# A change to a kernel

A Trainium2 kernel in raw Bass. Each change is traced through the code before it is run; then its result is given, and at the end why.

## The inputs

From the reference program:

~~~python
D_MODEL = 2048
BATCH = 1
SEQ = 256
DEPTH = 1
GRID_W = 64
CTX_LEN = 256
EPS = 1e-6
F32 = jnp.float32
SSD_D_INNER = 2048
SSD_HEADDIM = 64
SSD_HEADS = SSD_D_INNER // SSD_HEADDIM
SSD_GROUPS = 4
SSD_STATE = 128
SSD_CHUNK = 128
SSD_CONV = 5
SSD_GN = SSD_GROUPS * SSD_STATE
SSD_XBC = SSD_D_INNER + 2 * SSD_GN
HY_WIDTH = 2048
HY_ORDER = 2
HY_SHORT = 3
HY_EMB = 33
HY_BANDS = (HY_EMB - 1) // 2
HY_FILTER_HIDDEN = 64
HY_DECAY_TARGET = 1e-2
HY_FAST_DECAY_PCT = 0.3
HY_SLOW_DECAY_PCT = 1.5
N_BRANCH = 2
COL_Z = 0
COL_XBC = COL_Z + SSD_D_INNER
COL_DT = COL_XBC + SSD_XBC
COL_HY = COL_DT + 2 * SSD_HEADS
COL_GATE = COL_HY + (HY_ORDER + 1) * HY_WIDTH
IN_COLS = COL_GATE + N_BRANCH * D_MODEL
MOE_GROUPS = 4
MOE_PER_GROUP = 4
MOE_EXPERTS = MOE_GROUPS * MOE_PER_GROUP
MOE_HIDDEN = 512
MOE_TOPK = 2
kernel_name = 'hybrid_ssd_hyena_hmoe_dit_block'
~~~

The reference program's inputs, by name, type and shape:

~~~text
x: float32 [1, 256, 2048]
c: float32 [1, 2048]
ctx: float32 [1, 256, 2048]
c_ctx: float32 [2048]
ada_w: float32 [1, 2048, 12288]
ada_b: float32 [1, 12288]
norm1_g: float32 [1, 2048]
w_in: float32 [1, 2048, 15424]
ssd_conv_w: float32 [1, 5, 3072]
ssd_conv_b: float32 [1, 3072]
ssd_dt_bias: float32 [1, 2, 32]
ssd_a_log: float32 [1, 2, 32]
ssd_d: float32 [1, 32]
ssd_norm_g: float32 [1, 2048]
w_ssd_out: float32 [1, 2048, 2048]
hy_conv_w: float32 [1, 3, 6144]
hy_conv_b: float32 [1, 6144]
hy_f_w1: float32 [1, 33, 64]
hy_f_b1: float32 [1, 64]
hy_f_freq1: float32 [1, 64]
hy_f_w2: float32 [1, 64, 64]
hy_f_b2: float32 [1, 64]
hy_f_freq2: float32 [1, 64]
hy_f_w3: float32 [1, 64, 8192]
hy_bias: float32 [1, 2, 2048]
w_hy_out: float32 [1, 2048, 2048]
gate_b: float32 [1, 4096]
w_o: float32 [1, 2048, 2048]
norm2_g: float32 [1, 2048]
moe_w_rg: float32 [1, 2048, 4]
moe_b_rg: float32 [1, 4]
moe_w_re: float32 [1, 2048, 16]
moe_b_re: float32 [1, 16]
moe_w_gate: float32 [1, 16, 2048, 512]
moe_w_up: float32 [1, 16, 2048, 512]
moe_w_down: float32 [1, 16, 512, 2048]
final_g: float32 [2048]
~~~

## The kernel

This version passes the check below. Parts that the changes do not touch are left out, as marked.

~~~python
import math
from contextlib import ExitStack
import numpy as np
import concourse.bass as bass
from concourse import mybir
F32 = mybir.dt.float32
F32R = mybir.dt.float32r
ACT = mybir.ActivationFunctionType
ALU = mybir.AluOpType
AX_X = mybir.AxisListType.X
ds = bass.ds
P = 128
D = 2048
L = 256
KT = D // P
# ... lines 16 to 32 left out
SUB = 1024
RAW, HL = 8, 4
# ... lines 35 to 42 left out
VEC_AT, _n = {}, 0
for _name, _rows in VEC_ROWS:
    VEC_AT[_name] = _n
# ... lines 46 to 68 left out
    at = L / 2 - 0.5 - n
# ... lines 70 to 83 left out
        self.sem, self.base, self.i, self.per, self.local = sem, 0, None, 0, 0
# ... lines 85 to 88 left out
    def at(self, back=0):
# ... lines 90 to 94 left out
        self.base, self.local, self.i, self.per = self.base + self.local - start * per, 0, i, per
    def leave(self, end):
        assert self.local == self.per, (self.local, self.per)
        self.base, self.local, self.i = self.base + end * self.per, 0, None
# ... lines 99 to 102 left out
class Stream:
    def __init__(self, k, sem):
        self.k, self.done = k, 0
        self.full = [sem(f"raw_full{s}") for s in range(RAW)]
        self.w_used, self.hi_ready, self.lo_ready = sem("w_used"), sem("hi_ready"), sem("lo_ready")
        self.base = 0
# ... lines 109 to 114 left out
    def load(self, sp, j, src):
        sp.dma_start(self.slot(j, src.shape[1]), src).then_inc(self.full[j % RAW], 16)
    def wait_full(self, eng, i, per, j):
        eng.wait_ge(self.full[j % RAW], i * (16 * per // RAW) + 16 * (self.done // RAW + j // RAW + 1))
    def feed(self, sp, iters, per, src, used, following, start=0):
        base = self.base if used is self.lo_ready else 0
# ... lines 121 to 135 left out
    def split_hi(self, act, i, per, j):
        self.wait_full(act, i, per, j)
        act.wait_ge(self.w_used, i * per + (j + 1 + self.base))
        act.activation(self.k.w_hi[:, j % HL, :], self.k.raw[:, j % RAW, :], ACT.Copy).then_inc(self.hi_ready, 1)
    def split_lo(self, dve, i, per, j):
        dve.wait_ge(self.hi_ready, i * per + (j + 1 + self.base))
        dve.tensor_tensor(self.k.w_lo[:, j % HL, :], self.k.raw[:, j % RAW, :],
                          self.k.w_hi[:, j % HL, :].bitcast(F32), ALU.subtract).then_inc(self.lo_ready, 1)
# ... lines 144 to 147 left out
def build(nc, io, consts):
    ctx = ExitStack()
    with ctx:
        k = Box()
        addr = [(nc.sbuf_base + 63) // 64 * 64]
        end = nc.sbuf_usable_end
        def place(name, shape, dt=F32, at=None):
            size = -(-4 * int(np.prod(shape[1:])) // 32) * 32
            where = addr[0] if at is None else at
            t = nc.alloc_sbuf_tensor_at(name, list(shape), dt, offset=where)
            assert where + size <= end, (name, where + size - end)
            if at is None:
                addr[0] += size
            k.where[name] = (where, where + size)
            return t
        def after(name):
            return k.where[name][1]
        def sem(name):
            return ctx.enter_context(nc.semaphore(name))
        def sems(phase, *names):
            return [sem(f"{phase}_{n}") for n in names]
        k.where = {}
        k.own = Steps(sem("dve_own"))
        k.psum = [ctx.enter_context(nc.psum_tensor(f"bank{b}", [P, 512], F32)) for b in range(8)]
        k.raw = place("raw", [P, RAW, SUB])
        k.w_hi = place("w_hi", [P, HL, SUB], F32R)
        k.w_lo = place("w_lo", [P, HL, SUB], F32R)
        h_both = place("h", [P, 2, 2, KT, L], F32R)
        k.h_hi, k.h_lo = h_both[:, 0], h_both[:, 1]
        for part, name in enumerate(("h_hi", "h_lo")):
            start = k.where["h"][0] + part * 4 * 2 * KT * L
            k.where[name] = (start, start + 4 * 2 * KT * L)
        k.tri = place("tri", [P, 6, P])
        k.ident, k.upper, k.lower, k.below, k.above, k.ones = (k.tri[:, n, :] for n in range(6))
        k.vcol = place("vcol", [P, VEC_SLOTS * P])
        k.modc = place("modc", [P, 2, KT, 2])
# ... lines 184 to 189 stand in the diff
            c = VEC_AT[name] + tile
            return k.vcol[:, c:c + 1] if of is None else k.vcol[of, c:c + 1]
        ada_w = wview(io["ada_w"][0])
        w_in = wview(io["w_in"][0])
        def ada_src(i, j):
            return ada_w[:, j // 2:j // 2 + 1, ds(i * D + (j % 2) * SUB, SUB)]
        def ada_strips(pe, bank, j, w):
# ... lines 197 to 221 left out
        full = place("p1_full", [P, 4, 512], at=k.where["p1_toks"][0])
# ... lines 223 to 263 left out
        with nc.Block() as block:
# ... lines 265 to 417 left out
            def _(act):
                own = Steps(s.act)
                def slab_high(m):
                    n = place1[PROJ, m, 0]
                    act.wait_ge(st.full[n % RAW], 16 * (n // RAW + 1))
                    act.wait_ge(st.w_used, m + 1)
                    act.activation(k.w_hi[:, m % HL, :], k.raw[:, n % RAW, :], ACT.Copy).then_inc(st.hi_ready, 1)
# ... lines 425 to 431 left out
                act.wait_ge(s.cols, 3)
# ... lines 433 to 438 stand in the diff
                        act.wait_ge(s.in_ctx, 16)
# ... lines 440 to 446 left out
                act.activation(wdt_s[:, :, 0:64], wdt[:], ACT.Copy).then_inc(s.cact, 1)
                for kt in range(KT):
                    act.wait_ge(s.tokT, kt + 1)
                    act.activation(xt[:, :, kt, :], k.psum[kt % 4][:].rearrange("p (v n) -> p v n", v=2),
                                   ACT.Copy).then_inc(s.xt, 1)
# ... lines 452 to 465 left out
            def _(dve):
# ... lines 467 to 472 left out
                dve.tensor_copy(k.vcol[:, 0:2 * KT], k.psum[4][:, 0:2 * KT]).then_inc(s.cols, 1)
                def slab_low(m):
                    n = place1[PROJ, m, 0]
                    dve.wait_ge(st.hi_ready, m + 1)
                    dve.tensor_tensor(k.w_lo[:, m % HL, :], k.raw[:, n % RAW, :], k.w_hi[:, m % HL, :].bitcast(F32),
                                      ALU.subtract).then_inc(st.lo_ready, 1)
# ... lines 479 to 570 left out
        gacc = place("p2_gacc", [P, 2, 512], at=k.where["ct"][0])
        grow = place("p2_grow", [P, 512], at=k.where["p2_dtx"][0])
        ada_rows = nc.dram_tensor("ada_rows", (1, 4 * D), F32, kind="Internal").ap()
        k.ada_rows = ada_rows[0]
        BESIDE = 2
# ... lines 576 to 579 left out
        def beside_src(n):
# ... lines 581 to 583 left out
            return ada_w[:, 2 * j:2 * j + 2, 2 * D + 512 * i:2 * D + 512 * (i + 1)]
        def beside_full(eng, i, pos):
            eng.wait_ge(st.full[pos % RAW], i * 32 + 16 * (st.done // RAW - 1 + pos // RAW))
# ... lines 587 to 593 stand in the diff
            @block.sync
            def _(sp):
                sp.dma_start(bc[:, 0:2, :], io["ssd_dt_bias"].rearrange("a b h -> a (b h)")[0]
                             .partition_broadcast(P).rearrange("p (b h) -> p b h", b=2)).then_inc(s.bc, 16)
                sp.dma_start(bc[:, 2:4, :], io["ssd_a_log"].rearrange("a b h -> a (b h)")[0]
                             .partition_broadcast(P).rearrange("p (b h) -> p b h", b=2)).then_inc(s.bc, 16)
                sp.dma_start(bc[:, 4, :], io["ssd_d"][0].partition_broadcast(P)).then_inc(s.bc, 16)
                for n in range(RAW, len(order2) + RAW):
                    kind, i, j = order2[n - RAW]
# ... lines 603 to 609 stand in the diff
                pool.memset(pad[:], 0.0).then_inc(s.zeroed, 1)
                pool.tensor_tensor(halves[:], k.ident[:, 0:64], k.ident[:, 64:P], ALU.add).then_inc(s.zeroed, 1)
# ... lines 612 to 618 stand in the diff
                        pool.wait_ge(s.gbias, 16 * m)
# ... lines 620 to 626 stand in the diff
                start_sum(2)
                store_sum(0)
# ... lines 629 to 631 left out
                pool.wait_ge(k.ada_stored, 64)
            @block.tensor
            def _(pe):
# ... lines 635 to 666 left out
                def project(i, p, both, between):
                    pe.wait_ge(s.padded, i * 4 + 2 * p + 2)
                    n = 512 if both else L
                    for q in range(4):
                        j = 4 * p + q
                        pe.wait_ge(st.lo_ready, i * 8 + j + 1 + st.base)
# ... lines 673 to 679 left out
                        mm.then_inc(st.w_used, 1)
# ... lines 681 to 693 left out
                def second_turn():
                    pe.wait_ge(s.exps, 1)
# ... lines 696 to 704 stand in the diff
                        turn(i - 1, 1)
                    if beside:
                        beside_sum(i - 1)
# ... lines 708 to 720 stand in the diff
                act.sem_inc(s.padded, 4)
                act.sem_inc(s.silud, 2)
                act.wait_ge(s.zeroed, 1)
                def copy_out(i, p, both):
                    act.wait_ge(st.w_used, i * 8 + 4 * p + 4 + HL + st.base)
# ... lines 726 to 754 left out
                def decay_exps():
# ... lines 756 to 758 left out
                    act.activation(ex[:, 4:6, :], ex[:, 4:6, :], ACT.Exp).then_inc(s.exps, 1)
                def split(i, j):
                    beside_full(act, i, 2 * j)
# ... lines 762 to 771 stand in the diff
                    for j in (1, 2):
# ... lines 773 to 783 left out
                act.wait_ge(st.w_used, 8 + HL)
# ... lines 785 to 804 left out
            def _(dve):
# ... lines 806 to 864 left out
                def decay_rest():
# ... lines 866 to 871 left out
                    dve.wait_ge(s.exps, 1)
                    own.own(dve, dve.tensor_tensor(ex[:, 2:6, :], ex[:, 2:6, :], dtr[:], ALU.mult))
                def split(i, j):
                    dve.wait_ge(st.hi_ready, i * 8 + (j + 1 + st.base))
                    dve.tensor_tensor(k.w_lo[:, j % HL, :], k.raw[:, 2 * j % RAW, :],
                                      k.w_hi[:, j % HL, :].bitcast(F32), ALU.subtract).then_inc(st.lo_ready, 1)
                def beside(i, j):
                    m = i - BESIDE
                    pos = 2 * j + 1
                    beside_full(dve, i, pos)
                    if j == 0:
                        dve.wait_ge(s.gbias, 16 * (m + 1))
                    w = st.slot(pos, 2)
# ... lines 885 to 893 stand in the diff
                        beside(i, j)
                    tokens(i - 1, 0)
                    conv(i - 1, 1, True)
                    for j in range(4, 8):
                        split(i, j)
                        beside(i, j)
# ... lines 900 to 938 left out
        arow = place("p3_arow", [P, 512], at=hi0 + 3 * 4 * SUB)
        brow = place("p3_brow", [P, 512], at=after("p3_arow"))
        assert after("p3_brow") <= after("w_hi")
        s = Box()
        (s.ada_used, s.ada_row, s.ada_made, s.staged, s.cb, s.xw, s.states, s.hin, s.yoff, s.spans, s.spans_b,
         s.between, s.dec, s.mix, s.ydiag, s.ydone) = sems(
# ... lines 945 to 951 stand in the diff
                for n in range(RAW, 32 * VECTORS + RAW):
                    sp.wait_ge(s.ada_used, n - RAW + 1)
                    st.load(sp, n, ada_src(3 + n // 32, n % 32) if n < 32 * VECTORS else z_src(0, n - 32 * VECTORS))
            @block.gpsimd
            def _(pool):
# ... lines 957 to 959 left out
                for g in range(VECTORS):
                    pool.dma_start(brow[0:P:32, :], ada_b[:, ds((g + 1) * D, D)].rearrange("a (n c) -> (a n) c", n=4)
                                   ).then_inc(k.ada_stored, 16)
                    pool.wait_ge(k.ada_stored, 64 + g * 32 + 16)
# ... lines 964 to 966 left out
                    pool.dma_start(ada_rows[:, ds((g + 1) * D, D)].rearrange("a (n c) -> (a n) c", n=4), arow[0:P:32, :]
                                   ).then_inc(k.ada_stored, 16)
                    pool.wait_ge(k.ada_stored, 64 + g * 32 + 32)
                    pool.sem_inc(s.ada_made, 1)
            @block.tensor
            def _(pe):
                for g in range(GROUPS):
                    def ada(first, end):
                        for j in range(2 * first, 2 * end):
                            n = PER_PASS * g + j
                            if n % 32 == 0:
# ... lines 978 to 996 stand in the diff
                        pe.wait_ge(s.spans, g * 4 + z + 1)
# ... lines 998 to 1014 left out
                    def carried():
                        pe.wait_ge(s.hin, g + 1)
# ... lines 1017 to 1040 stand in the diff
                def vector_row(v):
                    act.wait_ge(s.ada_used, 32 * v + 32)
                    act.wait_ge(s.ada_made, 2 * v + 2)
                    act.activation(arow[:], k.psum[0][:], ACT.Copy).then_inc(s.ada_row, 1)
                for g in range(GROUPS):
                    act.wait_ge(s.ydone, g + 1)
                    act.activation(bgt[:], k.xbc_act[:, ds(g, 1), 0:L].rearrange("p a n -> p (a n)"), ACT.Copy)
                    act.activation(cgt[:], k.ct[:, ds(g, 1), :].rearrange("p a n -> p (a n)"),
                                   ACT.Copy).then_inc(s.staged, 1)
# ... lines 1050 to 1057 left out
                    def decays(z):
                        act.wait_ge(s.between, g * 4 + z + 1)
                        if z >= 2:
                            act.wait_ge(s.mix, g * 4 + z - 1)
                        act.activation(dec[:, z % 2, :, :].rearrange("p h n -> p (h n)"), k.psum[6 + z % 2][:],
# ... lines 1063 to 1080 stand in the diff
                dve.sem_inc(s.ydone, 1)
                def heads(table, n, col, g):
# ... lines 1083 to 1085 left out
                with dve.Fori(0, GROUPS) as g:
# ... lines 1087 to 1155 left out
                        dve.wait_ge(s.ydiag, g * 4 + 2 * c + 2)
                        own.inc(dve.tensor_tensor(y, y, k.psum[5 - 4 * c][:], ALU.add))
# ... lines 1158 to 1164 stand in the diff
        gz = place("p4_gz", [P, TT, GC], at=low)
# ... lines 1166 to 1168 left out
        k.merged = place("merged", [P, KT, L], at=cl)
        z = Box()
        (z.gate, z.yz, z.sq, z.ms, z.root, z.scaled, z.turned, z.full, z.hi, z.lo, z.sig, z.kept, z.kept0) = sems(
# ... lines 1172 to 1199 left out
        hyo_src = gate_out_src(1, wview(io["w_hy_out"][0]))
# ... lines 1201 to 1227 left out
        with nc.Block() as block:
# ... lines 1229 to 1281 left out
            def _(pe):
# ... lines 1283 to 1338 left out
                def project(b):
# ... lines 1340 to 1343 left out
                    for q in range(4):
                        j = HY0 + 4 * b + q
                        pe.wait_ge(st.lo_ready, j + 1 + st.base)
                        for c in range(2):
                            bank = k.psum[2 * (b % 2) + c]
# ... lines 1349 to 1722 left out
        def wo_src(i, j):
            return row_src(w_o, 0, 512, i, j)
        WO0, MOE0 = 64, 96
# ... lines 1726 to 1748 left out
        lt = place("lt", [P, KT, P], F32R, at=after("mt_hi"))
# ... lines 1750 to 1782 left out
        (s.gated, s.merged, s.in_b, s.in_c, s.in_g, s.hi9, s.lo9, s.read, s.xd) = sems(
            "p7", "gated", "merged", "in_b", "in_c", "in_g", "hi9", "lo9", "read", "xd")
        (s.in_r, s.norm, s.h2, s.turned, s.xt, s.wrs, s.ones_mm, s.raw, s.diag, s.full, s.hi, s.lo,
         s.made, s.ract, s.first, s.picks, s.picked, s.gx, s.lt_hi, s.lt_lo, s.turnp) = sems(
            "p10", "in_r", "norm", "h2", "turned", "xt", "wrs", "ones_mm", "raw", "diag", "full", "hi",
            "lo", "made", "ract", "first", "picks", "picked", "gx", "lt_hi", "lt_lo", "turnp")
        (s.silud, s.hid, s.hidt, s.hidt_hi, s.hidt_lo, s.summed, s.lread, s.spread,
         s.added, s.lhi, s.gfold, s.gs, s.hsm) = sems(
            "p11", "silud", "hid", "hidt", "hidt_hi", "hidt_lo", "summed", "lread",
            "spread", "added", "lhi", "gfold", "gs", "hsm")
        s.ready, s.stored = sems("p12", "ready", "stored")
# ... lines 1794 to 1799 stand in the diff
            return (e % 2, e // 2) if e < BOTH else (e // PER, e % PER)
# ... lines 1801 to 1823 left out
        place_of = {slab: n for n, slab in enumerate(order)}
        def gate_slab(e, q):
            return MOE0 + place_of[GATE, e, q]
        def up_slab(e, q):
# ... lines 1828 to 1834 stand in the diff
            kind, e, q = order[n - MOE0]
            g, m = who(e)
            if kind == DOWN:
                a = w_down[:, ds(base[g] + m, 1)][:, :, 2 * (q % 2):2 * (q % 2) + 2, (q // 2) * 512:(q // 2 + 1) * 512]
            else:
                a = (w_up if kind == UP else w_gate)[:, ds(base[g] + m, 1)][:, :, 2 * q:2 * q + 2, :]
            return a.rearrange("p e k f -> p (e k) f")
# ... lines 1842 to 1850 stand in the diff
                    if n == gate_slab(1, 0):
                        sp.wait_ge(s.first, 2)
# ... lines 1853 to 1859 stand in the diff
                            sp.wait_ge(s.ready, 4 + h + 1)
                        else:
                            sp.wait_ge(s.norm, 19 + h + 1)
                        cols = slice(h * SUB, (h + 1) * SUB)
                        sp.dma_start(io["out"][0, t * P:(t + 1) * P, cols], k.x[:, t, cols]).then_inc(s.stored, 16)
                sp.wait_ge(s.stored, 16 * 4)
            @block.gpsimd
            def _(pool):
                for n, src in enumerate((k.ada_rows[D:2 * D], k.ada_rows[2 * D:3 * D], io["norm2_g"][0])):
                    pool.dma_start(rows8[n * KT:(n + 1) * KT, :], src.rearrange("(r m) -> r m", m=P)).then_inc(s.in_c, 16)
                pool.dma_start(wr[:, :, 0:MG], wview(io["moe_w_rg"][0])).then_inc(s.in_c, 16)
                pool.dma_start(wr[:, :, MG:], wview(io["moe_w_re"][0])).then_inc(s.in_c, 16)
                pool.dma_start(br[:, 0:MG], io["moe_b_rg"][0].partition_broadcast(P)).then_inc(s.in_c, 16)
                pool.dma_start(br[:, MG:], io["moe_b_re"][0].partition_broadcast(P)).then_inc(s.in_c, 16)
                pool.dma_start(slots[:], consts["slots"]).then_inc(s.in_r, 16)
                pool.dma_start(k.above, consts["tri"][:, 4, :]).then_inc(s.in_r, 16)
                for m in range(4):
                    pool.memset(rpri[:, m:m + 1], float(m + 1))
# ... lines 1878 to 1886 stand in the diff
                pool.dma_start(fin[:], io["final_g"][0].partition_broadcast(P)).then_inc(s.in_r, 16)
                pool.wait_ge(s.in_r, 48)
                for n in range(4):
                    cols = slice(n * 512, (n + 1) * 512)
                    pool.wait_ge(s.h2, 2 * n + 2)
                    pool.tensor_tensor(k.macc[:, 1, cols], k.x[:, 1, cols], fin[:, cols], ALU.mult).then_inc(s.made, 1)
            @block.tensor
            def _(pe):
                for n in range(WO0):
# ... lines 1896 to 1898 left out
                    if j == 4 and i:
                        pe.wait_ge(s.merged, i)
                    pe.wait_ge(st.lo_ready, n + 1 + st.base)
# ... lines 1902 to 1909 left out
                    mm.then_inc(st.w_used, 1)
# ... lines 1911 to 1930 left out
                def logits(i):
                    pe.wait_ge(s.xt, i + 1)
                    for c in range(4):
                        kt = 4 * i + c
                        for t in range(TT):
# ... lines 1936 to 1943 stand in the diff
                    pe.wait_ge(s.lo9, j + 1)
                    for kk in range(2):
                        kt = 2 * j + kk
                        for t in range(TT):
                            tok = slice(t * P, (t + 1) * P)
                            mm = mm3(pe, k.psum[4 + 2 * (i % 2) + t][:], (in_hi[:, kt, tok], in_lo[:, kt, tok]),
                                     (st.hi(n, 2)[:, kk, :], st.lo(n, 2)[:, kk, :]), kt == 0, kt == KT - 1)
                    mm.then_inc(st.w_used, 1)
# ... lines 1952 to 1957 stand in the diff
                pe.wait_ge(s.diag, 1)
                pe.wait_ge(s.read, 4)
                for t in range(TT):
                    mm = pe.matmul(k.psum[4][:, t * P:(t + 1) * P], k.ones, diag[:, t, :], start=True, stop=True)
# ... lines 1962 to 1969 left out
                pe.matmul(tot[:, 72:76], k.ones, r[:, 1, 16:20], start=False, stop=True).then_inc(s.raw, 1)
# ... lines 1971 to 2027 left out
                def down(e, j):
                    n, slab = j // 2, down_slab(e, j)
# ... lines 2030 to 2057 left out
                def spread(q, n):
                    pe.wait_ge(s.lread, 4 * q + n + 1)
                    for t in range(TT):
# ... lines 2061 to 2067 left out
                        bank = spread_bank(q, n, t)
# ... lines 2069 to 2115 left out
            def _(act):
                def in_highs(i):
# ... lines 2118 to 2124 stand in the diff
                        if i:
                            act.wait_ge(s.merged, i)
                        for c in range(2):
                            bias = VEC_AT["gate_b"] + KT + 2 * i + c
                            ins = act.activation(g7[:, c, :], k.psum[c][:, 0:L], ACT.Sigmoid,
                                                 bias=k.vcol[:, bias:bias + 1])
# ... lines 2131 to 2140 left out
                def keep_xt(i):
                    act.wait_ge(s.turned, i + 2)
                    for c in range(2):
                        ins = act.activation(xt8[:, 4 * i + 2 * c:4 * i + 2 * c + 2, :].rearrange("p a n -> p (a n)"),
                                             k.psum[c][:], ACT.Copy)
# ... lines 2146 to 2154 stand in the diff
                        keep_xt(i - 1)
                squares_of(3)
# ... lines 2157 to 2161 left out
                def token_highs(kt):
                    act.wait_ge(s.full, kt + 1)
                    act.activation(k.ys_hi[:, kt, :], xs[:, kt % 3, :], ACT.Identity, bias=cc[:, kt:kt + 1]).then_inc(s.hi, 1)
                def picked_highs(kt):
# ... lines 2166 to 2173 left out
                    act.activation(lt[:, kt, 0:SM], gx[:, kt % 2, MID:MID + SM], ACT.Copy).then_inc(s.lt_hi, 1)
# ... lines 2175 to 2177 left out
                def silu(e):
                    act.wait_ge(st.w_used, gate_slab(e, 7) + 1 + HL + st.base)
# ... lines 2180 to 2184 left out
                def silu_folded(e):
# ... lines 2186 to 2188 left out
                    act.activation(gs[:].rearrange("p f n -> p (f n)"), k.psum[1][:, 0:4 * SM], ACT.Silu).then_inc(s.gs, 1)
                def hidden_hi(e):
                    if e:
                        act.wait_ge(st.w_used, down_slab(e - 1, 7) + 1 + HL + st.base)
                    if little(e):
                        act.wait_ge(s.hsm, e // 2 + 1)
                        act.activation(hidt_hi[:, :, 0:SM], gs[:], ACT.Copy).then_inc(s.hidt_hi, 1)
# ... lines 2196 to 2201 left out
                def light_highs(q):
                    if q:
                        act.wait_ge(s.spread, 8 * q)
                    for n in range(4):
                        cols = slice(n * 512, (n + 1) * 512)
                        if q == LIGHT - 1:
                            act.wait_ge(s.ready, n + 1)
                            act.activation(lout_hi[:, cols], lout[:, cols], ACT.Copy).then_inc(s.lhi, 1)
                        elif q:
                            act.wait_ge(st.w_used, down_slab(PER * (q + 2) - 1, 2 * n + 1) + 1 + HL + st.base)
                            act.activation(lout_hi[:, cols], k.psum[4 + n][:], ACT.Copy).then_inc(s.lhi, 1)
                        else:
                            act.wait_ge(s.summed, 4 * BOTH - 3 + n)
                            act.activation(lout_hi[:, cols], lout[:, cols], ACT.Copy).then_inc(s.lhi, 1)
# ... lines 2216 to 2222 stand in the diff
                            token_highs(2 * q + 3)
# ... lines 2224 to 2263 left out
                for h in range(2):
                    cols = slice(h * SUB, (h + 1) * SUB)
                    act.wait_ge(s.made, MADE + 2 * h + 2)
                    act.activation(k.x[:, 1, cols], k.macc[:, 1, cols], ACT.Copy, scale=rstd[:, 1:2]).then_inc(s.norm, 1)
            @block.vector
            def _(dve):
# ... lines 2270 to 2282 left out
                def merge(i):
                    dve.wait_ge(s.gated, i + 1)
                    dve.wait_ge(st.w_used, 8 * i + 8 + HL + st.base)
# ... lines 2286 to 2288 left out
                    m = k.merged[:, 2 * i:2 * i + 2, :]
                    dve.tensor_tensor(m, m, prod7[:], ALU.add).then_inc(s.merged, 1)
                def in_lows(i):
                    dve.wait_ge(s.hi9, i + 1)
# ... lines 2293 to 2300 stand in the diff
                        router_columns()
# ... lines 2302 to 2306 left out
                def residual(i):
                    dve.wait_ge(st.w_used, WO0 + 8 * i + 8 + HL + st.base)
# ... lines 2309 to 2316 left out
                        ins = dve.tensor_tensor(k.x[:, t, cols], k.x[:, t, cols], tmp9[:, t, :], ALU.add)
# ... lines 2318 to 2324 stand in the diff
                        in_lows(7)
# ... lines 2326 to 2339 left out
                dve.wait_ge(s.raw, 4)
                dve.wait_ge(s.made, 2)
# ... lines 2342 to 2414 left out
                def token_lows(kt):
                    dve.wait_ge(s.hi, kt + 1)
                    dve.scalar_tensor_tensor(out=k.ys_lo[:, kt, :], in0=xs[:, kt % 3, :], scalar=cc[:, kt:kt + 1],
                                             in1=k.ys_hi[:, kt, :].bitcast(F32), op0=ALU.add,
                                             op1=ALU.subtract).then_inc(s.lo, 1)
                def picked_lows(kt):
                    dve.wait_ge(s.lt_hi, kt + 1)
                    dve.tensor_tensor(mt_lo[:, kt, :], gx[:, kt % 2, 0:MID], mt_hi[:, kt, :].bitcast(F32), ALU.subtract)
                    dve.tensor_tensor(lt[:, kt, SM:P], gx[:, kt % 2, MID:MID + SM], lt[:, kt, 0:SM].bitcast(F32),
                                      ALU.subtract).then_inc(s.lt_lo, 1)
# ... lines 2425 to 2445 left out
                def expert_weights():
# ... lines 2447 to 2455 left out
                    dve.sem_inc(s.picks, 1)
                    do(dve.tensor_tensor(hcomb, o1, wide(heavy, PER), ALU.mult))
                def way_back():
                    dve.wait_ge(s.turnp, 1)
                    dve.tensor_copy(back[:, 0:2, :], k.psum[4][:].rearrange("p (q n) -> p q n", q=2))
                    dve.tensor_copy(back[:, 2, :], k.psum[5][:, 0:L])
                    do(dve.tensor_copy(lcomb[:], k.psum[5][:, 256:256 + LIGHT * PER].rearrange("p (q n) -> p q n", q=LIGHT)))
                    dve.sem_inc(s.picks, 1)
                def hidden(e):
                    dve.wait_ge(st.w_used, up_slab(e, 7) + 1 + HL + st.base)
# ... lines 2466 to 2481 left out
                def hidden_lo(e):
                    dve.wait_ge(s.hidt_hi, e + 1)
                    if little(e):
                        dve.tensor_tensor(hidt_hi[:, :, SM:P], gs[:], hidt_hi[:, :, 0:SM].bitcast(F32),
                                          ALU.subtract).then_inc(s.hidt_lo, 1)
# ... lines 2487 to 2492 left out
                def add_up(e, n):
                    dve.wait_ge(st.w_used, down_slab(e, 2 * n + 1) + 1 + HL + st.base)
# ... lines 2495 to 2502 left out
                    else:
                        for t in range(TT):
                            bank = k.psum[4 + 2 * (n % 2) + t]
# ... lines 2506 to 2510 left out
                def read_light(q):
                    for n in range(4):
                        cols = slice(n * 512, (n + 1) * 512)
                        dve.wait_ge(s.lhi, 4 * q + n + 1)
                        dve.tensor_tensor(lout_lo[:, cols], k.psum[4 + n][:] if q else lout[:, cols],
                                          lout_hi[:, cols].bitcast(F32), ALU.subtract).then_inc(s.lread, 1)
# ... lines 2517 to 2534 left out
                token_scaled(0)
# ... lines 2536 to 2542 stand in the diff
                        if q < 7:
# ... lines 2544 to 2644 left out
def kernel(**inputs):
# ... lines 2646 to 2648 left out
    arrays, io, consts = {}, {}, {}
    for name, value in inputs.items():
# ... lines 2651 to 2654 left out
        io[name] = nc.dram_tensor("in_" + name, a.shape, F32, kind="ExternalInput").ap()
    for name, a in shape_constants().items():
        arrays["table_" + name] = a
        consts[name] = nc.dram_tensor("table_" + name, a.shape, F32, kind="ExternalInput").ap()
    io["out"] = nc.dram_tensor("out", (1, L, D), F32, kind="ExternalOutput").ap()
# ... lines 2660 to 2662 left out
~~~

## The check

Each version is built for the chip and then run in the instruction-level simulator with its race detector on. The run must end, and the outputs must be finite and agree with the reference within bounds. A version can fail by a data race, a semaphore race, a deadlock, NaN or inf, wrong values, a read of memory that it has not written, or a refusal by the build. The simulator fills memory that was never written with NaN and refuses most reads of bytes that still belong to an earlier tile.

## Change 1, to the kernel above

~~~diff
--- before.py
+++ after.py
@@ -184,6 +184,7 @@
         k.cpad = place("cpad", [P, KT, 32])
         k.small = place("small", [P, 64])
         k.hmid = place("hmid", [P, L])
+        g2c = place("g2c", [P, KT], at=end - 64)
         free = addr[0]
         st = Stream(k, sem)
         def vec(name, tile, of=None):
@@ -433,6 +434,7 @@
                 act.activation(k.cpad[:, :, 0:2].rearrange("p kt v -> p v kt"),
                                k.vcol[:, VEC_AT["c"]:VEC_AT["c"] + 2 * KT].rearrange("p (v kt) -> p v kt", v=2),
                                ACT.Silu).then_inc(s.cact, 1)
+                act.activation(g2c[:], k.vcol[:, VEC_AT["c"]:VEC_AT["c"] + KT], ACT.Silu)
                 act.wait_ge(s.in_tok, 16)
                 for t in range(4):
                     if t == 2:
@@ -587,7 +589,7 @@
         s = Box()
         (s.padded, s.conved, s.silud, s.turned, s.tok_copied, s.zeroed,
          s.bc, s.dt_sb, s.dt_tok, s.soft, s.act, s.dts, s.sums, s.rest,
-         s.exps, s.gbias, s.gadd, s.gsum, s.grow, k.ada_stored) = sems(
+         s.exps, s.gbias, k.gadd, k.gsum, k.grow, k.ada_stored) = sems(
             "p2", "padded", "conved", "silud", "turned", "tok_copied", "zeroed", "bc",
             "dt_sb", "dt_tok", "soft", "act", "dts", "sums", "rest", "exps", "gbias", "gadd", "gsum", "grow", "ada_stored")
         with nc.Block() as block:
@@ -603,7 +605,7 @@
                     if kind == "x":
                         sp.wait_ge(st.lo_ready, st.base + 8 * i + j + 1)
                     else:
-                        sp.wait_ge(s.gadd, 16 * i + 2 * j + 2)
+                        sp.wait_ge(k.gadd, 16 * i + 2 * j + 2)
                     st.load(sp, n, beside_src(n) if n < len(order2) else ada_src(3, n - len(order2)))
             @block.gpsimd
             def _(pool):
@@ -612,7 +614,7 @@
                 pool.wait_ge(s.rest, 1)
                 def start_sum(m):
                     if m >= 2:
-                        pool.wait_ge(s.gsum, m - 1)
+                        pool.wait_ge(k.gsum, m - 1)
                     pool.memset(gacc[:, m % 2, :], 0.0).then_inc(s.zeroed, 1)
                     pool.wait_ge(s.zeroed, m + 3)
                     if m:
@@ -620,7 +622,7 @@
                     pool.dma_start(gacc[0:1, m % 2, :], io["ada_b"][0:1, 2 * D + 512 * m:2 * D + 512 * (m + 1)]
                                    ).then_inc(s.gbias, 16)
                 def store_sum(m):
-                    pool.wait_ge(s.grow, m + 1)
+                    pool.wait_ge(k.grow, m + 1)
                     pool.dma_start(ada_rows[:, 512 * m:512 * (m + 1)], grow[0:1, :]).then_inc(k.ada_stored, 16)
                 start_sum(0)
                 start_sum(1)
@@ -696,9 +698,9 @@
                     turn(0, 1)
                 def beside_sum(i):
                     pe.wait_ge(s.tok_copied, min(i * 4 + 6, 24))
-                    pe.wait_ge(s.gadd, i * 16 - 16 * BESIDE + 16)
+                    pe.wait_ge(k.gadd, i * 16 - 16 * BESIDE + 16)
                     pe.matmul(k.psum[4][0:32, :], k.ones[:, 0:32], gacc[:, (i - BESIDE) % 2, :], start=True,
-                              stop=True).then_inc(s.gsum, 1)
+                              stop=True).then_inc(k.gsum, 1)
                 def body(i, first=False, last=False, beside=False):
                     project(i, 0, not last, {0: step_tokens, 2: first_turn, 3: decay_sums} if first else {})
                     if not first:
@@ -708,13 +710,13 @@
                     project(i, 1, not last, {1: second_turn} if first else {})
                     if not last:
                         if beside:
-                            pe.wait_ge(s.grow, i - BESIDE)
+                            pe.wait_ge(k.grow, i - BESIDE)
                         turn(i, 0)
                 body(1, first=True)
                 for i in range(2, 5):
                     body(i, beside=i > BESIDE)
                 body(5, last=True, beside=True)
-                pe.wait_ge(s.grow, 3)
+                pe.wait_ge(k.grow, 3)
                 beside_sum(5)
             @block.scalar
             def _(act):
@@ -762,10 +764,10 @@
                     act.wait_ge(st.w_used, i * 8 + (j + 1 + st.base))
                     act.activation(k.w_hi[:, j % HL, :], k.raw[:, 2 * j % RAW, :], ACT.Copy).then_inc(st.hi_ready, 1)
                 def row(i):
-                    act.wait_ge(s.gsum, i - BESIDE + 1)
+                    act.wait_ge(k.gsum, i - BESIDE + 1)
                     if i > BESIDE:
                         act.wait_ge(k.ada_stored, 16 * (i - BESIDE))
-                    act.activation(grow[0:32, :], k.psum[4][0:32, :], ACT.Copy).then_inc(s.grow, 1)
+                    act.activation(grow[0:32, :], k.psum[4][0:32, :], ACT.Copy).then_inc(k.grow, 1)
                 def body(i, last=False, beside=False):
                     split(i, 0)
                     silu(i - 1, 0, True)
@@ -885,9 +887,9 @@
                     for kk in range(2):
                         kt = 2 * j + kk
                         if kt:
-                            dve.wait_ge(s.gadd, 16 * m + kt)
+                            dve.wait_ge(k.gadd, 16 * m + kt)
                         dve.scalar_tensor_tensor(out=gacc[:, m % 2, :], in0=w[:, kk, :], scalar=k.cpad[:, kt, 0:1],
-                                                 in1=gacc[:, m % 2, :], op0=ALU.mult, op1=ALU.add).then_inc(s.gadd, 1)
+                                                 in1=gacc[:, m % 2, :], op0=ALU.mult, op1=ALU.add).then_inc(k.gadd, 1)
                 def body(i, last=False):
                     for j in range(4):
                         split(i, j)
@@ -945,7 +947,7 @@
             "p3", "ada_used", "ada_row", "ada_made", "staged", "cb", "xw", "states", "hin", "yoff", "spans",
             "spans_b", "between", "dec", "mix", "ydiag", "ydone")
         ada_b = io["ada_b"][0:1, 2 * D:]
-        VECTORS, PER_PASS = 3, 24
+        VECTORS, PER_PASS = 2, 16
         with nc.Block() as block:
             @block.sync
             def _(sp):
@@ -978,19 +980,20 @@
                                 pe.wait_ge(s.ada_row, n // 32 + 1)
                             st.wait_full(pe, g, PER_PASS, j)
                             ada_strips(pe, k.psum[0], n % 32, st.slot(j, 1)).then_inc(s.ada_used, 1)
-                    ada(0, 2)
+                    ada(0, 1)
                     pe.wait_ge(s.staged, g * 2 + 2)
                     for c in range(TT):
                         mm = pe.matmul(k.psum[5][:, c * P:(c + 1) * P], bgt[:, c * P:(c + 1) * P],
                                        cgt[:, c * P:(c + 1) * P], start=True, stop=True)
                     mm.then_inc(s.cb, 1)
-                    ada(2, 3)
+                    ada(1, 2)
                     pe.wait_ge(s.xw, g + 1)
                     for d in range(2):
                         for t in range(TT):
                             pe.matmul(k.psum[1 + d][:], bg[:, TT + t, :], xw[:, 2 * d + t, :],
                                       start=(t == 0), stop=(t == TT - 1))
-                        ada(3 + d, 4 + d)
+                        if d == 0:
+                            ada(2, 3)
                     pe.matmul(k.psum[3][:], bg[:, 0, :], xw[:, 4, :], start=True, stop=True)
                     pe.matmul(k.psum[4][:], bg[:, 1, :], xw[:, 5, :], start=True, stop=True).then_inc(s.states, 1)
                     def between(z):
@@ -1017,24 +1020,21 @@
                         for bank, c, state in ((1, 0, h0[:, 0, :]), (2, 0, hin[:, 1, :]), (3, 1, hin[:, 0, :]),
                                                (4, 1, h0[:, 1, :])):
                             mm = pe.matmul(k.psum[bank][:], cgt[:, c * P:(c + 1) * P], state, start=True, stop=True)
-                            if bank == 2:
-                                ada(7, 8)
                         mm.then_inc(s.yoff, 1)
                     between(0)
-                    ada(5, 6)
+                    ada(3, 4)
                     between(1)
-                    ada(6, 7)
+                    ada(4, 5)
                     carried()
                     within(0)
-                    ada(8, 9)
+                    ada(5, 6)
                     between(2)
+                    ada(6, 7)
                     within(1)
-                    ada(9, 10)
+                    ada(7, 8)
                     between(3)
                     within(2)
-                    ada(10, 11)
                     within(3)
-                    ada(11, 12)
             @block.scalar
             def _(act):
                 act.sem_inc(s.ada_row, 1)
@@ -1063,18 +1063,14 @@
                                        ACT.Exp).then_inc(s.dec, 1)
                     spans_b(0)
                     spans_b(1)
-                    if g == 1:
-                        vector_row(0)
                     decays(0)
                     spans_b(2)
                     decays(1)
-                    if g == 2:
-                        vector_row(1)
                     spans_b(3)
                     decays(2)
+                    if g % 2:
+                        vector_row(g // 2)
                     decays(3)
-                    if g == 3:
-                        vector_row(2)
             @block.vector
             def _(dve):
                 own = k.own
@@ -1158,7 +1154,7 @@
                     dve.wait_ge(own.sem, own.at())
                     dve.sem_inc(s.ydone, 1)
                     own.leave(GROUPS)
-        st.done += 96
+        st.done += 64
         k.ys_hi = place("ys_hi", [P, KT, L], F32R, at=free)
         k.ys_lo = place("ys_lo", [P, KT, L], F32R, at=after("ys_hi"))
         low = after("ys_lo")
@@ -1794,6 +1790,30 @@
         w_gate = io["moe_w_gate"][0].rearrange("e (kt p) f -> p e kt f", p=P)
         w_up = io["moe_w_up"][0].rearrange("e (kt p) f -> p e kt f", p=P)
         w_down = io["moe_w_down"][0].rearrange("e (ft p) n -> p e ft n", p=P)
+        g2acc = place("p7_g2acc", [P, D], at=k.where["lt"][0])
+        g2row = place("p7_g2row", [P, 512], at=after("p7_g2acc"))
+        BESIDE0, BESIDE1 = 9, 73
+        STORED = 64 + 32 * VECTORS
+        ring7 = []
+        for n in range(MOE0):
+            ring7.append((n, None))
+            if n % 2 and BESIDE0 <= n < BESIDE1:
+                ring7.append((None, (n - BESIDE0) // 2))
+        place7 = {slab: at for at, slab in enumerate(ring7)}
+        SHIFT = 32
+        def ring_at(n):
+            return place7[n, None] if n < MOE0 else n + SHIFT
+        def ring_full(eng, at):
+            eng.wait_ge(st.full[at % RAW], 16 * (st.done // RAW + at // RAW + 1))
+        def split_hi(act, n):
+            at = ring_at(n)
+            ring_full(act, at)
+            act.wait_ge(st.w_used, n + 1 + st.base)
+            act.activation(k.w_hi[:, n % HL, :], k.raw[:, at % RAW, :], ACT.Copy).then_inc(st.hi_ready, 1)
+        def split_lo(dve, n):
+            dve.wait_ge(st.hi_ready, n + 1 + st.base)
+            dve.tensor_tensor(k.w_lo[:, n % HL, :], k.raw[:, ring_at(n) % RAW, :],
+                              k.w_hi[:, n % HL, :].bitcast(F32), ALU.subtract).then_inc(st.lo_ready, 1)
         PICKED = (2, 0, 1)
         BOTH = 2 * PER
         def who(e):
@@ -1828,7 +1848,7 @@
             return MOE0 + place_of[UP, e, q]
         def down_slab(e, j):
             return MOE0 + place_of[DOWN, e, j]
-        MADE = 2
+        MADE = 3
         def spread_bank(q, n, t):
             return 1 + 2 * t - (n % 2 if q == LIGHT - 1 else 0)
         def expert_src(n, base):
@@ -1842,9 +1862,19 @@
         with nc.Block() as block:
             @block.sync
             def _(sp):
-                for n in range(RAW, MOE0):
-                    sp.wait_ge(st.lo_ready, n - RAW + 1 + st.base)
-                    st.load(sp, n, hyo_src(n // 8, n % 8) if n < WO0 else wo_src((n - WO0) // 8, n % 8))
+                def released(at):
+                    n, m = ring7[at]
+                    if m is None:
+                        sp.wait_ge(st.lo_ready, n + 1 + st.base)
+                    else:
+                        sp.wait_ge(k.gadd, 64 + m + 1)
+                for at in range(RAW, len(ring7)):
+                    released(at - RAW)
+                    n, m = ring7[at]
+                    if m is not None:
+                        st.load(sp, at, ada_src(5, m))
+                    else:
+                        st.load(sp, at, hyo_src(n // 8, n % 8) if n < WO0 else wo_src((n - WO0) // 8, n % 8))
                 sp.wait_ge(s.first, 1)
                 base = [sp.value_load(first[0:1, 0:1], min_val=0, max_val=EXPERTS - PER)]
                 for n in range(MOE0, MOE0 + 24 * EXPERTS):
@@ -1853,7 +1883,7 @@
                         base += [sp.value_load(first[0:1, q:q + 1], min_val=0, max_val=EXPERTS - PER)
                                  for q in range(1, MG)]
                     sp.wait_ge(st.lo_ready, n - RAW + 1 + st.base)
-                    st.load(sp, n, expert_src(n, base))
+                    st.load(sp, n + SHIFT, expert_src(n, base))
                 for h in range(2):
                     for t in range(TT):
                         if t == 0:
@@ -1878,9 +1908,16 @@
                     ins = pool.memset(pri[:, m:m + 1], float(4 - m))
                 ins.then_inc(s.made, 1)
                 pool.tensor_tensor(halves8[:], k.ident[:, 0:SM], k.ident[:, SM:P], ALU.add).then_inc(s.made, 1)
+                pool.memset(g2acc[:], 0.0).then_inc(s.made, 1)
+                pool.wait_ge(s.made, 3)
+                pool.dma_start(g2acc[0:1, :], io["ada_b"][0:1, 5 * D:6 * D]).then_inc(k.ada_stored, 16)
                 pool.wait_ge(st.w_used, WO0 - 4 + HL + st.base)
                 pool.dma_start(gt1[:], k.ada_rows[0:D].partition_broadcast(P)).then_inc(s.in_b, 16)
                 pool.dma_start(k.x[:], io["x"][0].rearrange("(t p) d -> p t d", p=P)).then_inc(s.in_b, 16)
+                pool.wait_ge(k.grow, 5)
+                pool.dma_start(k.ada_rows[3 * D:4 * D].rearrange("(n c) -> n c", n=4), g2row[0:P:32, :]
+                               ).then_inc(k.ada_stored, 16)
+                pool.wait_ge(k.ada_stored, STORED + 32)
                 pool.wait_ge(st.w_used, MOE0 + HL + st.base)
                 pool.dma_start(gt2[:], k.ada_rows[3 * D:4 * D].partition_broadcast(P)).then_inc(s.in_g, 16)
                 pool.wait_ge(s.summed, 4 * BOTH)
@@ -1936,8 +1973,17 @@
                             mm = pe.matmul(k.psum[2 + t][:, 0:MG + EXPERTS], xt8[:, kt, t * P:(t + 1) * P], wrs[:, kt, :],
                                            start=(kt == 0), stop=(kt == KT - 1))
                     mm.then_inc(s.raw, 1)
+                def gate_row():
+                    pe.wait_ge(s.merged, 8)
+                    pe.wait_ge(k.gadd, 64 + 32)
+                    for n in range(4):
+                        mm = pe.matmul(k.psum[3][32 * n:32 * n + 32, :], k.ones[:, 0:32],
+                                       g2acc[:, n * 512:(n + 1) * 512], start=True, stop=True)
+                    mm.then_inc(k.gsum, 1)
                 for n in range(WO0, MOE0):
                     i, j = (n - WO0) // 8, n % 8
+                    if n == BESIDE1:
+                        gate_row()
                     if j == 0 and i >= 2:
                         pe.wait_ge(s.read, i - 1)
                     pe.wait_ge(st.lo_ready, n + 1 + st.base)
@@ -1952,6 +1998,8 @@
                     if i and j == 3:
                         turn_x(i - 1)
                     if i and j == 5:
+                        if i == 1:
+                            pe.wait_ge(k.grow, 5)
                         logits(i - 1)
                 turn_x(3)
                 logits(3)
@@ -2118,7 +2166,7 @@
                     act.wait_ge(s.merged, i + 1)
                     act.activation(in_hi[:, 2 * i:2 * i + 2, :], k.merged[:, 2 * i:2 * i + 2, :], ACT.Copy).then_inc(s.hi9, 1)
                 for n in range(WO0):
-                    st.split_hi(act, 0, 0, n)
+                    split_hi(act, n)
                     i, j = n // 8, n % 8
                     if j == 7:
                         act.wait_ge(st.w_used, 8 * i + 4 + HL + st.base)
@@ -2146,9 +2194,12 @@
                     ins.then_inc(s.xt, 1)
                 for n in range(WO0, MOE0):
                     i, j = (n - WO0) // 8, n % 8
-                    st.split_hi(act, 0, 0, n)
+                    split_hi(act, n)
                     if i == 0 and j == 3:
                         in_highs(7)
+                    if n == BESIDE1 + 2:
+                        act.wait_ge(k.gsum, 5)
+                        act.activation(g2row[:], k.psum[3][:], ACT.Copy).then_inc(k.grow, 1)
                     if i and j == 5:
                         squares_of(i - 1)
                     if i and j == 7:
@@ -2216,7 +2267,7 @@
                 token_highs(0)
                 token_highs(1)
                 for n, (kind, e, q) in enumerate(order, MOE0):
-                    st.split_hi(act, 0, 0, n)
+                    split_hi(act, n)
                     if kind == GATE and e == 0:
                         if q < 7:
                             token_highs(2 * q + 2)
@@ -2293,8 +2344,23 @@
                     tiles = slice(2 * i, 2 * i + 2)
                     dve.tensor_tensor(in_lo[:, tiles, :], k.merged[:, tiles, :], in_hi[:, tiles, :].bitcast(F32),
                                       ALU.subtract).then_inc(s.lo9, 1)
+                def beside(n):
+                    if not (n % 2 and BESIDE0 <= n < BESIDE1):
+                        return
+                    m = (n - BESIDE0) // 2
+                    at = place7[None, m]
+                    ring_full(dve, at)
+                    if m == 0:
+                        dve.wait_ge(k.ada_stored, STORED + 16)
+                    if m >= 2:
+                        dve.wait_ge(k.gadd, 64 + m - 1)
+                    cols = slice((m % 2) * SUB, (m % 2 + 1) * SUB)
+                    dve.scalar_tensor_tensor(out=g2acc[:, cols], in0=k.raw[:, at % RAW, :],
+                                             scalar=g2c[:, m // 2:m // 2 + 1], in1=g2acc[:, cols], op0=ALU.mult,
+                                             op1=ALU.add).then_inc(k.gadd, 1)
                 for n in range(WO0):
-                    st.split_lo(dve, 0, 0, n)
+                    split_lo(dve, n)
+                    beside(n)
                     if n % 8 == 3 and n > 8:
                         merge(n // 8 - 1)
                     if n == 14:
@@ -2318,7 +2384,8 @@
                     ins.then_inc(s.xd, 1)
                 for n in range(WO0, MOE0):
                     i, j = (n - WO0) // 8, n % 8
-                    st.split_lo(dve, 0, 0, n)
+                    split_lo(dve, n)
+                    beside(n)
                     if i == 0 and j == 2:
                         merge(7)
                     if i == 0 and j == 4:
@@ -2536,7 +2603,7 @@
                 token(0)
                 token(1)
                 for n, (kind, e, q) in enumerate(order, MOE0):
-                    st.split_lo(dve, 0, 0, n)
+                    split_lo(dve, n)
                     if e >= EXPERTS - 2 and kind != DOWN and q % 2:
                         gated_sum(8 * (e - EXPERTS + 2) + (4 if kind == UP else 0) + q // 2)
                     if kind == GATE and e == 0:
~~~

### Trace

1. Hunks in order.
 - `g2c` [P,16] is placed at `end - 64`.
 - Phase 1 ScalarE writes `g2c` with Silu.
 - `gadd`, `gsum`, `grow` move from `s` to `k`.
 - Phase 3: `VECTORS, PER_PASS` go 3, 24 to 2, 16; the `ada(...)` calls are redistributed; `vector_row` moves; `st.done += 64`.
 - Last block: `g2acc` and `g2row` go over `lt` and the bytes after it; `ring7`, `place7`, `SHIFT = 32` and new split helpers appear; `MADE = 3`.
 - SP loads by ring position. Pool adds a memset, a bias DMA and a row store.
 - PE adds `gate_row` on bank 3 and a wait before `logits(0)`. ScalarE copies bank 3 to `g2row`. VectorE adds `beside(n)`.

2. `g2c`: 16 fp32 are 64 bytes, rounded to 64, so `where + size` equals `end` and the assert holds. The source is `vcol[c : c+KT]`, read after `s.cols` reaches 3. `cpad[:, kt, 0]` is Silu of the same column, so `g2c[:, kt]` equals the factor phase 2 uses. It has no increment; its reader is several blocks later. Whether a left-out placement reaches the last 64 bytes cannot be read from the printed lines.

3. Renamed counts. Phase 2 runs m = 0..3 with 16 adds each, so `k.gadd` ends at 64. `beside_sum(5)` waits 80 - 32 + 16 = 64. `k.gsum` and `k.grow` end at 4. The later block's 64 + m + 1 and 5 start from there.

4. Phase 3 PE order: (0,1),(1,2),(2,3),(3,4) if the unchanged body is run with the printed calls? The d loop now calls only `ada(2, 3)`, followed by (3,4),(4,5),(5,6),(6,7),(7,8). That is eight units of two, 16 slabs, each once. Four groups give 64 = 32 * 2. `wait_full` adds 16*16//8 = 32 per group, two fills per slot, correct. SP runs n = 8..71: 8..63 from `ada_src(3 + n // 32, ...)`, 64..71 from `z_src(0, 0..7)`, the last waiting `ada_used` 64. `done` grows by 64, a multiple of 8.

5. Can `vector_row` now block the group? In g = 1 ScalarE waits `ada_used` 32 after `decays(2)`, before `decays(3)`. PE reaches `ada(7, 8)` after `within(1)`, before `between(3)` and `within(2)`. `within(1)` rests on decays 0 and 1, already issued, and `between(2)` on spans, with `spans_b(3)` already issued. So 32 arrives without `decays(3)`. PE at n = 32 (g = 2) waits `ada_row` 2, supplied by the initial increment and `vector_row(0)`. At g = 3 the wait is 64, the same shape. `ada_made` thresholds 2 and 4 stay the first two of the former three. No cycle shows.

6. Ring order. n = 0..9 take positions 0..9, m = 0 position 10, n = 10, 11 positions 11, 12, m = 1 position 13. Odd n from 9 to 71 gives 32 extras; n = 71 is at 102, m = 31 at 103, n = 72 at 104, n = 95 at 127. The eight preloaded slabs are positions 0..7, all plain. For n = 96, SP waits slab 88, which sits at 120 = 128 - 8, and loads position 128. So `SHIFT` agrees, and 32 mod 8 = 0 keeps slots.

7. Slot reuse. Position 18 reuses the slot of 10; `released(10)` waits `k.gadd` 65, the end of the m = 0 add. Plain positions wait `lo_ready`, which follows the high split. Full targets are 16*(done//8 + at//8 + 1): position 10 needs the second fill, position 103 the thirteenth. Each load waits for release, so one slot never has two DMAs in flight.

8. The VectorE accumulation: does a same-engine read-after-write go unwaited? The Trainium skill's VectorE page says the DRAIN does not make that safe. m = 2 waits 65, the completion of m = 0, on the same 1024-column half; m = 31 waits 94, completion of m = 29. m = 0 and 1 touch disjoint halves. `ada_src(5, m)` selects row tile m // 2 and half m % 2, matching `g2c[:, m // 2]` and `cols`.

9. Who initializes `g2acc`? Pool memset raises `made` to 3, Pool waits 3, then the DMA puts chunk 5 of the bias in row 0. `ada_stored` is 64 + 64 = 128 before the block; VectorE waits 144. The second DMA on it comes only after `grow` 5, downstream of all adds, so it cannot meet that wait. Pool then waits 160 before the `gt2` read. `MADE = 3` absorbs the extra increment; the wait on `made` 2 covers the first two increments still.

10. `gate_row` at n = 73 waits `merged` 8 and `gadd` 96. VectorE reaches `beside(71)` from `split_lo(71)`, which needs only earlier weight slabs used; `merge(7)` is at n = 66. Residual work for i = 0 waits slab 71's use, which precedes n = 73 on PE. No cycle is visible. The four matmuls start at partitions 0, 32, 64, 96 with M = 32, N = 512: one bank, distinct column tiles, and the PSUM page makes their `start` clearing per quadrant. Ones times `g2acc` adds the bias once.

11. Bank 3 traffic. ScalarE at n = 75 waits `gsum` 5 and copies. PE's next printed writer of banks 2 and 3 is `logits(0)` at n = 77, after `grow` 5. `keep_xt` uses banks 0 and 1, the output projection 4..7. Could ScalarE hang at 75? `split_hi(75)` needs slab 71 used and PE gets to 73 by then. The `gate_row` wait on `merged` covers earlier VectorE readers.

12. Store: `g2row[0:P:32, :]` supplies four rows of 512 to `ada_rows[3D:4D]`, the range `gt2` reads. The `k.x` load is issued before Pool waits `grow` 5, so `residual` is not starved. `lt` writes on ScalarE come after its own `gsum` 5 wait. The placement of the tile behind `lt` that `g2row` overlays is left out.

13. Names: `VECTORS`, `ada_src`, `order` and `st` are in `build`'s scope; expert loads use `n + SHIFT`, and both splits use `ring_at`. Operands of the added VectorE operation are SBUF fp32 with a [P,1] scalar.

14. Weighing: the counts, ring positions and added waits agree at both ends. The riskiest new access is the `g2acc`/`g2row` overlay; its reads are closed by `gsum` 5, `grow` 5 and `pool.wait_ge(k.ada_stored, STORED + 32)`, with the unseen layout the remaining doubt. The forecast is a pass.

Verdict before the run: it passes the check (chance of passing: 70 in 100).

### Result

The version was refused by the build.

~~~text
AssertionError: SBUF tensor g2c_59 offset=229304 not aligned to 32
  line 2727, in kernel: build(nc, io, consts)
  line 187, in build: g2c = place("g2c", [P, KT], at=end - 64)
  line 157, in place: t = nc.alloc_sbuf_tensor_at(name, list(shape), dt, offset=where)
~~~

## Trying a fix

The allocator refuses `g2c` because its offset, 229304, is not a multiple of 32. The added `at=end - 64` sets this off: `end` is 229304 + 64 = 229368, which leaves 24 over a multiple of 32. `place` rounds sizes to 32 but passes `at` on unrounded, and its assert tests only the end address, so step 2's arithmetic did not catch it. A repair has to supply an aligned offset with 64 bytes below `end`. Rounding down gives 229280, ending at 229344. Placing `g2c` at `addr[0]` would also align, but would move `free` and what stands on it. `p7_g2acc` and `p7_g2row` start at tile boundaries, already multiples of 32, so they need no mending.

~~~diff
--- before.py
+++ after.py
@@ -185,5 +185,5 @@
         k.small = place("small", [P, 64])
         k.hmid = place("hmid", [P, L])
-        g2c = place("g2c", [P, KT], at=end - 64)
+        g2c = place("g2c", [P, KT], at=(end - 64) // 32 * 32)
         free = addr[0]
         st = Stream(k, sem)
~~~

Offset 229280 satisfies the alignment and the bound. Since other tiles start and end on multiples of 32, one that ended below 229304 also ends by 229280, so the 24 bytes given up bring no new overlap. The doubt is a left-out tile that reaches the top of the memory, or a left-out tile behind `lt` under `p7_g2row`, which the refusal would have hidden. The printed counts and waits agree, so a pass is likelier than not. Chance of passing: 68 in 100.

The patched version failed with a data race.

~~~text
RaceCondition: Single-core race (core 0)
WRITE(back_11654) without proper synchronization with prior op READ(p7_g2row_11676) that updates p2_ada_stored to 160, but this WRITE only waited on p2_ada_stored >= 144. The prior op is SDMA packets on SWDGE queue 0 (qPoolDynamic) engines 0,1,2,3 (#70 on engine 0).
Prior Instruction I-13682 :  PL DMACopy wait:S[p2_grow]>=5 out=[dt.float32@ada_rows_set+6144:[[512, 4], [1, 512]]] in=[dt.float32@p7_g2row_11676_set:[[16384, 4], [1, 512]]] queue=qPoolDynamic mode=Copy oob_is_err=True cce_op=AluOpType.bypass single_packet=False ant_dge_precooked=False  update:S[p2_ada_stored]+=16
Current Instruction I-21840 : DVE TensorCopy wait:S[p10_turnp]>=1 out=[dt.float32r@back_11654_set:[[768, 128], [1, 512]]] in=[dt.float32@bank4_set:[[512, 128], [1, 512]]] 
~~~

### A second try, on top of the first

The first fault is gone: the build accepts `g2c` at the rounded offset. A race that the refusal hid now shows. `p7_g2row` lies behind `lt`, on bytes of `back`. Pool, after `k.grow` 5, issues the DMA that reads `g2row[0:P:32, :]`; its completion brings `ada_stored` from 144 to 160. In `way_back`, VectorE waits `s.turnp` 1 and writes `back[:, 0:2, :]`, having waited only for 144, the bias load in `beside`. Pool's own wait for `STORED + 32` orders nothing on VectorE. The added `g2row` placement set this off. A repair can supply VectorE's wait for 160 before the copies into `back`. Placing it in `way_back` keeps the overlay and holds back no earlier VectorE work. The overlaid `lt` needs no such wait: ScalarE waits `k.gsum` 5.

~~~diff
--- before.py
+++ after.py
@@ -2525,4 +2525,5 @@
                 def way_back():
                     dve.wait_ge(s.turnp, 1)
+                    dve.wait_ge(k.ada_stored, STORED + 32)
                     dve.tensor_copy(back[:, 0:2, :], k.psum[4][:].rearrange("p (q n) -> p q n", q=2))
                     dve.tensor_copy(back[:, 2, :], k.psum[5][:, 0:L])
~~~

At 160 the row store has finished reading `g2row`, and Pool issued it after `grow` 5, so ScalarE's write of the row is ordered too. No cycle arises: the store depends on work up to n = 75, before the turn that raises `turnp`. What remains open is whether `back` covers all of the overlaid bytes; another left-out tile there could race with the same read. The single named writer makes a pass likely. Chance of passing: 80 in 100.

The patched version passed the check.

The run confirms both repairs together for the check: an aligned `g2c`, and a VectorE wait that orders `way_back` after the row store's read; the patched version was not run on a chip. The patch cures both faults. It gives up 24 bytes below `end` and any overlap of the store with `way_back`. Rounding `at` down in `place` would also have served for the first fault. The first try's remark that `p7_g2row` needs no mending held for its alignment only. That `turnp` comes after n = 75 was a guess at left-out lines.

## Why change 1 failed

Two rules decide the case. The allocator takes an SBUF offset only at a multiple of 32, as the message says; `place` rounds the size but not `at`, and `nc.sbuf_usable_end` is not rounded either. Before the change, bump-allocated tensors were safe because `addr` starts at a multiple of 64 and grows by multiples of 32.

The second fault showed once the build went through. A compute engine may overwrite a DMA's source only with an instruction ordered after that DMA's completion. The Trainium skill's DMA page gives the completion semaphore as the ordering that a kernel author has. Pool's wait after the row store reached no write that VectorE makes in `way_back`. Before the change `p7_g2row` did not exist, so no DMA read those bytes as a gate row and `s.turnp` was enough.

VectorE had waited for 144 on the same semaphore, but that counts the bias load, an earlier transfer, and says nothing of the store.

On a chip. The build refuses this version, so no program exists and nothing reaches a chip.

The trace in hindsight. Step 2 went wrong by what it left out. It rightly says "`where + size` equals `end` and the assert holds" and moves on to whether other tensors reach those bytes. It took the start to be as good as any other. The printed code points at the gap: the first address is rounded by `(nc.sbuf_base + 63) // 64 * 64`, while `end = nc.sbuf_usable_end` is not. `g2c` is the only new placement counted back from `end`. Step 13 checks dtype and memory of the new operand but not its offset.

Step 14 also claims too much: `pool.wait_ge(k.ada_stored, STORED + 32)` holds only Pool back before its `gt2` load. Step 12's `gsum` 5 covers the matmul reads of `g2acc`, not the DMA's read of `g2row`, so neither step closes later writes by other engines over `g2row`. The second run found such a write. Step 12 had named the unseen tile behind `lt`, and step 14 left it as a doubt; the patched version closes it with a wait in `way_back`.

To carry over. When a change places a tensor at an explicit offset, such as one counted back from the end of SBUF, check the start against the allocator's 32-byte alignment as well as the end against the limit. When it overlays a tensor that a DMA reads, make each compute engine that later writes those bytes wait, directly or through another wait, for that DMA's completion.
